# A change to a kernel

A Trainium2 kernel in raw Bass. Each change is traced through the code before it is run; then its result is given, and at the end why.

## The inputs

From the reference program:

~~~python
D_MODEL = 1024
BATCH = 1
SEQ = 512
DEPTH = 1
DEC_BATCH = 8
DEC_SEQ = 1
PAST_LEN = 2048
PAGE_SIZE = 128
M_HEADS = 4
M_HEAD_DIM = 128
M_WIDTH = M_HEADS * M_HEAD_DIM
M_CONV = 4
M_CHUNK = 64
A_HEADS = 8
A_KV_HEADS = 2
A_HEAD_DIM = 64
A_WIDTH = A_HEADS * A_HEAD_DIM
A_GROUP = A_HEADS // A_KV_HEADS
A_SCALE = A_HEAD_DIM ** -0.5
CMP_STRIDE = 16
CMP_BLOCK = 2 * CMP_STRIDE
CMP_HIDDEN = A_HEAD_DIM
SEL_BLOCK = 64
N_SEL = 16
WINDOW = 512
Q_BLOCK = 128
R_HEADS = 8
R_HEAD_DIM = 64
R_WIDTH = R_HEADS * R_HEAD_DIM
R_DECAY_RANK = 64
R_A_RANK = 64
R_GATE_RANK = 128
R_COLS = 3 * R_WIDTH + R_DECAY_RANK + R_A_RANK + R_GATE_RANK
LN_X_EPS = 64e-5
D_FF = ((-(-8 * D_MODEL // 3)) + 255) // 256 * 256
IN_SPLITS = (2 * M_WIDTH, M_WIDTH, M_WIDTH, 2 * M_HEADS,
             A_WIDTH, 6 * A_KV_HEADS * A_HEAD_DIM, 3 * A_HEADS,
             R_COLS, 3 * D_MODEL)
IN_COLS = sum(IN_SPLITS)
RMS_EPS = 1e-6
NEG = -1e30
FORCE = 1e9
~~~

The reference program's inputs, by name, type and shape:

~~~text
x_prompt: float32 [1, 512, 1024]
x_sample: float32 [8, 1, 1024]
cache_cmp_k: float32 [1, 160, 128, 2, 64]
cache_cmp_v: float32 [1, 160, 128, 2, 64]
cache_slc_k: float32 [1, 160, 128, 2, 64]
cache_slc_v: float32 [1, 160, 128, 2, 64]
cache_win_k: float32 [1, 8, 512, 2, 64]
cache_win_v: float32 [1, 8, 512, 2, 64]
state_mlstm_conv: float32 [1, 8, 3, 1024]
state_mlstm_C: float32 [1, 8, 4, 128, 128]
state_mlstm_n: float32 [1, 8, 4, 128]
state_mlstm_m: float32 [1, 8, 4]
state_rwkv_shift: float32 [1, 8, 1, 1792]
state_rwkv: float32 [1, 8, 8, 64, 64]
page_table: int32 [8, 16]
norm1_g: float32 [1, 1024]
w_in: float32 [1, 1024, 8224]
mlstm_if_bias: float32 [1, 2, 4]
mlstm_conv_w: float32 [1, 4, 1024]
mlstm_conv_b: float32 [1, 1024]
nsa_cmp_pe: float32 [1, 2, 32, 64]
nsa_cmp_w1: float32 [1, 2, 2048, 64]
nsa_cmp_w2: float32 [1, 2, 64, 64]
rwkv_mu: float32 [1, 1792]
rwkv_w0: float32 [1, 512]
rwkv_w2: float32 [1, 64, 512]
rwkv_a0: float32 [1, 512]
rwkv_a2: float32 [1, 64, 512]
rwkv_g2: float32 [1, 128, 512]
rwkv_k_k: float32 [1, 512]
rwkv_k_a: float32 [1, 512]
rwkv_r_k: float32 [1, 8, 64]
rwkv_ln_g: float32 [1, 512]
rwkv_ln_b: float32 [1, 512]
w_branch_m: float32 [1, 512, 1024]
w_branch_a: float32 [1, 512, 1024]
w_branch_r: float32 [1, 512, 1024]
w_out: float32 [1, 1024, 1024]
norm2_g: float32 [1, 1024]
w_gate_up: float32 [1, 1024, 5632]
w_down: float32 [1, 2816, 1024]
final_norm_g: float32 [1024]
~~~

## The kernel

This version passes the check below. Parts that the changes do not touch are left out, as marked.

~~~python
from contextlib import ExitStack
import concourse.bass as bass
from concourse import mybir
import numpy as np
F32 = mybir.dt.float32
I32 = mybir.dt.int32
ALU = mybir.AluOpType
ACT = mybir.ActivationFunctionType
AX = mybir.AxisListType
D, T, NS = 1024, 512, 8
TOK = T + NS
HALF = TOK // 2
KT = D // 128
MH, MD = 4, 128
NPAGE, PAGE = 16, 128
# ... lines 16 to 62 left out
    at, cols, out = 0, {}, []
# ... lines 64 to 68 left out
def block_selector():
    e = np.zeros((128, NPAGE, 2, 64))
# ... lines 71 to 80 left out
class Counts:
# ... lines 82 to 96 left out
    def moved(self, name, *index, lane=""):
        return self._add(f"moved_{name}{lane}", (name, *index), 16)
# ... lines 99 to 103 left out
    def at(self, *name):
        key, value = self.known[name] if self.known else ("pe_steps", 1)
        return self.sem(key), value
def v3(ap, a):
    return ap.rearrange("p (a n) -> p a n", a=a)
def build(nc, io, known, phases):
    ctx = ExitStack()
    with ctx:
        counts = Counts(nc, ctx, known)
        sem, step, tile_done, moved, so_far, at = (counts.sem, counts.step, counts.tile_done, counts.moved,
                                                   counts.so_far, counts.at)
# ... lines 115 to 121 left out
        gate_rows = nc.dram_tensor("gate_rows", (24, 128, TOK), F32).ap()
# ... lines 123 to 125 left out
        ring = sb("ring", RING * 1024)
# ... lines 127 to 200 left out
        def spill_act(act, i, bank):
            if i:
                act.wait_ge(*at("gate_out", i - 1))
            nc.scalar.activation(halves(gst[:, :]), pair(bank), ACT.Sigmoid).then_inc(*step("act", "g_sig", i))
            act.wait_ge(*so_far("act"))
            act.dma_start(gate_rows[i], gst[:, :]).then_inc(*moved("gate_out", i))
# ... lines 207 to 1111 left out
        UNITS = [(qt, g, br) for qt in range(4) for g in range(2) for br in range(2)]
        KB = [(i, kb) for i, (qt, g, br) in enumerate(UNITS) for kb in range(qt + 1)]
# ... lines 1114 to 1162 left out
        def gates_in(p, i):
            if i >= 2:
                p.wait_ge(*at("b_merged", i - 2))
            p.wait_ge(*at("gate_out", GATE_ORDER.index(BRANCHES[i])))
            p.dma_start(GIN[i % 2], gate_rows[GATE_ORDER.index(BRANCHES[i])]).then_inc(*moved("gate_in", i, lane=i % 2))
        XP = Pb[0].rearrange("p j n -> p (j n)").rearrange("p (kv j l n) -> p kv j l n", kv=2, j=2, l=16)
        HBANK = (3, 4, 6, 7)
        class Attn:
            def pe(pe):
# ... lines 1172 to 1177 left out
                for i, br in enumerate((3, 5)):
                    for st in range(4):
                        ins = nc.tensor.transpose(PS[:, i, st * 128:(st + 1) * 128], KV[:, br, st * 128:(st + 1) * 128], id128)
# ... lines 1181 to 1222 left out
                def scores(i):
                    qt, g, br = UNITS[i]
# ... lines 1225 to 1228 left out
                    for j in range(4):
                        ins = nc.tensor.matmul(PS[:, j, 0:W], Q[q, j, qt * 128:W], KV[q, (2, 4)[br], 0:W], start=True, stop=True)
                    ins.then_inc(*step("pe", "sc_ps", i))
                scores(0)
                for i, (qt, g, br) in enumerate(UNITS):
                    if g == 0 and br == 0:
# ... lines 1235 to 1241 left out
                    if br == 0:
# ... lines 1243 to 1246 left out
                    for kb in range(qt + 1):
# ... lines 1248 to 1253 left out
                        ins = nc.tensor.matmul(PS[:, o, :], VR2[:, br, kb, :], PTb[n % 2], start=False, stop=br == 1 and kb == qt)
                        ins.then_inc(*step("pe", "pv", n))
                pe.wait_ge(*so_far("pe"))
            def act(act):
# ... lines 1258 to 1268 left out
                for i, (qt, g, br) in enumerate(UNITS):
                    if g == 0 and br == 0:
# ... lines 1271 to 1290 left out
                    if br == 1:
# ... lines 1292 to 1295 left out
            def dve(v):
# ... lines 1297 to 1317 left out
                def cmp(qt):
# ... lines 1319 to 1359 left out
                for i, (qt, g, br) in enumerate(UNITS):
                    if g == 0 and br == 0:
                        cmp(qt)
# ... lines 1363 to 1367 left out
                    h = 8 * (br + 1) + 4 * g
# ... lines 1369 to 1378 left out
                            v.wait_ge(*at("pt_ps", n))
                            if n >= 2:
                                v.wait_ge(*at("pv", n - 2))
                            nc.vector.tensor_copy(PTb[n % 2], PS[:, 4, :]).then_inc(*step("dve", "pt", n))
                        stall_dve(v, stall_kb(i, kb))
            def pool(p):
                p.dma_start(w1d.rearrange("p kv j l h -> p (kv j l h)"), io["w1d"]).then_inc(*moved("w1d"))
                p.dma_start(w1.rearrange("p kv l j h -> p (kv l j h)"), io["w1"]).then_inc(*moved("w1"))
                p.dma_start(ped, io["pe"]).then_inc(*moved("ped"))
                p.dma_start(w2, io["w2"]).then_inc(*moved("w2"))
                p.wait_ge(*at("a_evac", 9))
                p.dma_start(io["o_kv"], KVr).then_inc(*moved("kv_out"))
                p.wait_ge(*at("table"))
                key_pages(p, 0, 1)
                for i in range(2):
                    gates_in(p, i)
                for b in range(NS):
                    p.dma_start(io["o_winp"][b], io["win"][:, b, :, 1:512].rearrange("p k n -> k p n")).then_inc(*moved("win_out"))
                for i in range(2, 16):
                    gates_in(p, i)
                p.wait_ge(*at("win_out"))
                p.wait_ge(*at("kv_out"))
        a = KEEP
        NSLOT = 23
        WIN = [Qr[:, i * 512:(i + 1) * 512] for i in range(2)]
        HIDS = take(512)
        HID, HSGs = HIDS[:, 0:256], HIDS[:, 256:512]
        KCs = take(128)
        QD = take(NS * 8).rearrange("p (b h) -> p b h", b=NS)
        SC_ = take(NSLOT * 64).rearrange("p (s n) -> p s n", s=NSLOT)
        VCs = take(NS * 128).rearrange("p (b f) -> p b f", b=NS)
        MXs, SMs = take(192), take(192)
        MXT = take(1)
        DGm = take(192)
        GBs = take(192)
        spent = w1d.rearrange("p kv j l h -> p (kv j l h)")
        ONEW = spent[:, 2048:4096].rearrange("p (k b f) -> p k b f", k=2, b=NS)
        BSEL = spent[:, 0:2048].rearrange("p (g n) -> p g n", g=NPAGE)
        OH = spent[:, 0:1024]
        PGRP = take(16)
        RANK, RSEL = take(NBLK), take(NBLK)
        TOP8 = take(8)
        ADDT = take(16)
        ADD = take(256).rearrange("p (g n) -> p g n", g=NPAGE)
        G24D = take(192)
        VPw = [ap.rearrange("p (g f) -> p g f", g=4) for ap in (
            Qr[:, 1024:1536], Qr[:, 1536:2048], KVr[:, 0:512], KVr[:, 512:1024], SGe[:, 0:512], HIDS, *WIN)]
        base = TOP - 4680 - KT * TOK - TOK - 128 - 2 * NPAGE * 384
        assert a <= base and base + NPAGE * 384 >= attn_end
        PG = [region(base + x * NPAGE * 384, NPAGE * 384).rearrange("p (g k n) -> p g k n", g=NPAGE, k=3) for x in (1, 0)]
        tab = region(TOP - 4680 - KT * TOK - TOK - 128, 128).bitcast(I32)
        VP = [PG[i // 3].rearrange("p g k n -> p (g k n)")[:, i % 3 * 2048:(i % 3 + 1) * 2048].rearrange("p (g f) -> p g f", g=NPAGE)
              for i in range(6)] + [xn[:, i * 2048:(i + 1) * 2048].rearrange("p (g f) -> p g f", g=NPAGE) for i in range(2)]
        VORDER = (6, 7, 0, 1, 2, 3, 4, 5)
        LAST_GATE = max(f for f, (kind, _) in enumerate(FILL_ITEMS) if kind == "gate")
        assert a <= TOP - 4680, a
        SLOTS = {"sel": (0, 17), "win": (17, 22), "cmp": (22, 23)}
        def page(queue, b, pg):
            n_pool = io["pages"].shape[0]
            return bass.ds(queue.value_load(tab[0:1, b * NPAGE + pg:b * NPAGE + pg + 1], min_val=0, max_val=n_pool - 1), 1)
        def key_pages(queue, b, lane):
            if b >= 2:
                queue.wait_ge(*at("s_sc_ps", b - 2))
                queue.wait_ge(*at("s_hid_ps", b - 2))
            for pg in range(lane, NPAGE, 2):
                queue.dma_start(PG[b % 2][:, pg], io["pages"][page(queue, b, pg)].rearrange("a p k n -> p (a k) n")).then_inc(
                    *moved("pages", b, lane, lane=2 * lane + b % 2))
        def value_pages(queue, b, lane):
            if b < 6:
# ... lines 1448 to 1454 stand in the diff
        class Sample:
            def pe(pe):
                pe.wait_ge(*at("g24d"))
                ins = nc.tensor.matmul(PS[:, 7, 0:192], C("ones")[0:24, :], G24D[0:24, :], start=True, stop=True)
                ins.then_inc(*step("pe", "gb_ps"))
                for i, kv in enumerate((3, 5)):
                    for b in range(NS):
                        ins = nc.tensor.transpose(PS[0:1, 3 + 2 * i + b // 4, b % 4 * 128:b % 4 * 128 + 128], KV[:, kv, T + b:T + b + 1], id128)
                ins.then_inc(*step("pe", "new_v_ps"))
                pe.wait_ge(*at("new_v"))
                pe.wait_ge(*at("gb"))
                pe.wait_ge(*at("qd"))
                for b in range(NS + 2):
                    if b < NS:
                        p_ = PG[b % 2]
                        for lane in range(2):
                            pe.wait_ge(*at("pages", b, lane))
                        if b >= 1:
                            pe.wait_ge(*at("s_x", b - 1))
                        for kv in range(2):
                            for l in range(8):
                                ins = nc.tensor.matmul(PS[:, kv, 0:256], w1[:, kv, l, :, :].rearrange("p j h -> p (j h)"),
                                                       p_[:, :, kv, l * 16:(l + 1) * 16], start=l == 0, stop=l == 7)
                        ins.then_inc(*step("pe", "s_hid_ps", b))
                    if b >= 2:
                        c = b - 2
                        pe.wait_ge(*at("s_kvc", c))
                        if c >= 1:
                            pe.wait_ge(*at("s_cmp_scores", c - 1))
                        ins = nc.tensor.matmul(PS[0:127, 6, 0:8], KCs[:, 0:127], QD[:, c, :], start=True, stop=True)
                        ins.then_inc(*step("pe", "s_cmp_ps", c))
                    if 1 <= b <= NS:
                        c = b - 1
                        pe.wait_ge(*at("s_x", c))
                        if c >= 1:
                            pe.wait_ge(*at("s_hid_parts", c - 1))
                        for kv in range(2):
                            for g in range(2):
                                for j in range(2):
                                    n = g * 128 + j
                                    ins = nc.tensor.matmul(PS[64 * g:64 * g + 64, 7, kv * 128:kv * 128 + 127], id128[:, 64 * j:64 * j + 64],
                                                           HALVES[c % 2][kv][:, n:n + 127], start=j == 0, stop=j == 1)
                        ins.then_inc(*step("pe", "s_hc_ps", c))
                    if b < NS:
                        if b >= 1:
                            pe.wait_ge(*at("s_scores", b - 1))
                        for pg in range(NPAGE):
                            ins = nc.tensor.matmul(PS[:, 2, pg * 8:pg * 8 + 8], p_[:, pg, 2, :], QD[:, b, :], start=True, stop=True)
                        nc.tensor.matmul(PS[0:1, 2, 128:136], KV[:, 2, T + b:T + b + 1], QD[:, b, :], start=True, stop=True)
                        pe.wait_ge(*at("win", b))
                        for i in range(4):
                            nc.tensor.matmul(PS[:, 2, 136 + i * 8:144 + i * 8], WIN[b % 2][:, i * 128:(i + 1) * 128], QD[:, b, :], start=True, stop=True)
                        ins = nc.tensor.matmul(PS[0:1, 2, 168:176], KV[:, 4, T + b:T + b + 1], QD[:, b, :], start=True, stop=True)
                        ins.then_inc(*step("pe", "s_sc_ps", b))
                    if 1 <= b <= NS:
                        c = b - 1
                        pe.wait_ge(*at("s_hid", c))
                        if c >= 1:
                            pe.wait_ge(*at("s_kvc", c - 1))
                        for g in range(2):
                            q = slice(64 * g, 64 * g + 64)
                            nc.tensor.matmul(PS[q, 3, 0:127], w2[q, 0:64], HID[q, 0:127], start=True, stop=True)
                        for g in range(2):
                            q = slice(64 * g, 64 * g + 64)
                            ins = nc.tensor.matmul(PS[0:127, 4 + g, 0:64], HID[q, 128:255], w2[q, 64:128], start=True, stop=True)
                        ins.then_inc(*step("pe", "s_kvc_ps", c))
                def softmax(br):
                    pe.wait_ge(*at("s_max", br))
                    ins = nc.tensor.transpose(PS[0:64, 0, 0:128], MXs[:, 0:64], id128)
                    ins.then_inc(*step("pe", "s_maxt_ps", br))
                    pe.wait_ge(*at("s_maxd", br))
                    ins = nc.tensor.matmul(PS[:, 1, 0:64], C("ones")[0:64, :], DGm[0:64, 0:64], start=True, stop=True)
                    ins.then_inc(*step("pe", "s_maxb_ps", br))
                    pe.wait_ge(*at("s_sum", br))
                    ins = nc.tensor.matmul(PS[:, 2, 0:64], C("ones"), SMs[:, 0:64], start=True, stop=True)
                    ins.then_inc(*step("pe", "s_sum_ps", br))
                pe.wait_ge(*at("s_cmp_scores", NS - 1))
                softmax("cmp")
                pe.wait_ge(*at("pgrp"))
                ins = nc.tensor.matmul(PS[0:16, 3, 0:NBLK], PGRP, C("covers"), start=True, stop=True)
                ins.then_inc(*step("pe", "rank_ps"))
                pe.wait_ge(*at("rsel"))
                ins = nc.tensor.transpose(PS[0:32, 4, 0:16], RSEL[0:16, 0:32], id128[0:16, 0:16])
                ins.then_inc(*step("pe", "addt_ps"))
                pe.wait_ge(*at("addt"))
                pe.wait_ge(*at("blocksel"))
                for pg in range(NPAGE):
                    ins = nc.tensor.matmul(PS[:, 3, pg * 16:pg * 16 + 16], BSEL[0:32, pg, :], ADDT[0:32, :], start=True, stop=True)
                ins.then_inc(*step("pe", "add_ps"))
                softmax("sel")
# ... lines 1545 to 1554 stand in the diff
                        nc.tensor.matmul(out[pg % 4], SC_[:, pg, o], VP[b][:, pg, :], start=pg < 4, stop=False, tile_position=(0, 32 * (pg % 4)))
                    for i in range(4):
                        nc.tensor.matmul(out[i], SC_[:, 17 + i, o], VPw[b][:, i, :], start=False, stop=i == 3, tile_position=(0, 32 * i))
                    nc.tensor.matmul(out[0], SC_[0:1, 16, o], ONEW[0:1, 0, b, :], start=False, stop=True, tile_position=(0, 0))
                    nc.tensor.matmul(out[1], SC_[0:1, 21, o], ONEW[0:1, 1, b, :], start=False, stop=True, tile_position=(0, 32))
                    ins = nc.tensor.matmul(out[2], SC_[0:127, 22, o], VCs[0:127, b, :], start=False, stop=True, tile_position=(0, 64))
                    ins.then_inc(*step("pe", "s_pv", b))
                for x in range(2):
                    pe.wait_ge(*at("s_o", x))
                    for b in range(4 * x, 4 * x + 4):
                        ins = nc.tensor.matmul(PS[:, 5, b * 8:b * 8 + 8], OH[:, b * 128:b * 128 + 128],
                                               C("fold")[:, b % 4 * 8:b % 4 * 8 + 8], start=True, stop=True)
                ins.then_inc(*step("pe", "s_o_ps"))
                pe.wait_ge(*so_far("pe"))
            def act(act):
                for b in range(NS + 1):
                    if b < NS:
                        act.wait_ge(*at("s_hid_ps", b))
                        if b >= 2:
                            act.wait_ge(*at("s_hc_ps", b - 2))
                        for kv in range(2):
                            nc.scalar.copy(HALVES[b % 2][kv].rearrange("p (g s n) -> p g s n", g=2, s=NPAGE),
                                           PS[:, kv, 0:256].rearrange("p (s g n) -> p g s n", g=2, s=NPAGE)).then_inc(*step("act", "s_x", b))
                    if b >= 1:
                        act.wait_ge(*at("s_hc_ps", b - 1))
                        if b >= 2:
                            act.wait_ge(*at("s_kvc_ps", b - 2))
                        for kv in range(2):
                            src = PS[:, 7, kv * 128:kv * 128 + 127]
                            nc.scalar.activation(HID[:, kv * 128:kv * 128 + 127], src, ACT.Identity, bias=PEB[:, kv:kv + 1]).then_inc(*step("act"))
                            nc.scalar.activation(HSGs[:, kv * 128:kv * 128 + 127], src, ACT.Sigmoid, bias=PEB[:, kv:kv + 1]).then_inc(*step("act", "s_hid_parts", b - 1))
                for br in ("cmp", "sel", "win"):
# ... lines 1587 to 1597 stand in the diff
                nc.vector.tensor_tensor(G24D[0:24, :].rearrange("p (r b h) -> p r b h", r=3, b=NS),
                                               g24[0:24, T:TOK].unsqueeze(1).unsqueeze(3).broadcast_to([24, 3, NS, 8]),
                                               id128[0:24, 0:24].rearrange("p (r h) -> p r h", r=3).unsqueeze(2).broadcast_to([24, 3, NS, 8]),
                                               ALU.mult).then_inc(*step("dve", "g24d"))
                nc.vector.memset(QD, 0.0).then_inc(*step("dve"))
                v.wait_ge(*so_far("dve"))
                for g in range(2):
                    q = slice(64 * g, 64 * g + 64)
                    nc.vector.tensor_copy(QD[q, :, 4 * g:4 * g + 4], Q[q, :, T:TOK].rearrange("p j b -> p b j")).then_inc(*step("dve", "qd"))
                v.wait_ge(*at("gb_ps"))
                nc.vector.tensor_copy(GBs, PS[:, 7, 0:192]).then_inc(*step("dve", "gb"))
                v.wait_ge(*at("new_v_ps"))
                nc.vector.tensor_copy(ONEW[0:1].rearrange("p k b f -> p (k b f)").rearrange("p (a n) -> p a n", a=4), PS[0:1, 3:7, :]).then_inc(*step("dve", "new_v"))
                for b in range(NS + 2):
                    if b >= 2:
                        c = b - 2
                        v.wait_ge(*at("s_cmp_ps", c))
                        nc.vector.tensor_scalar(SC_[0:127, 22, c * 8:c * 8 + 8], PS[0:127, 6, 0:8], SCALE, None, ALU.mult).then_inc(*step("dve", "s_cmp_scores", c))
                    if b < NS:
                        o = slice(b * 8, b * 8 + 8)
                        v.wait_ge(*at("s_sc_ps", b))
                        nc.vector.tensor_scalar(SC_[:, 0:16, o], PS[:, 2, 0:128].rearrange("p (s h) -> p s h", s=16), SCALE, None, ALU.mult).then_inc(*step("dve"))
                        nc.vector.tensor_scalar(SC_[0:1, 16, o], PS[0:1, 2, 128:136], SCALE, None, ALU.mult).then_inc(*step("dve"))
                        nc.vector.tensor_scalar(SC_[:, 17:21, o], PS[:, 2, 136:168].rearrange("p (s h) -> p s h", s=4), SCALE, None, ALU.mult).then_inc(*step("dve"))
                        nc.vector.tensor_scalar(SC_[0:1, 21, o], PS[0:1, 2, 168:176], SCALE, None, ALU.mult).then_inc(*step("dve", "s_scores", b))
                    if 1 <= b <= NS:
                        c = b - 1
                        v.wait_ge(*at("s_hid_parts", c))
                        nc.vector.tensor_tensor(v3(HID, 2)[:, :, 0:127], v3(HID, 2)[:, :, 0:127], v3(HSGs, 2)[:, :, 0:127], ALU.mult).then_inc(*step("dve", "s_hid", c))
                        v.wait_ge(*so_far("dve"))
                        v.wait_ge(*at("s_kvc_ps", c))
                        nc.vector.tensor_copy(KCs[:, 0:127], PS[:, 3, 0:127]).then_inc(*step("dve"))
                        nc.vector.tensor_copy(v3(VCs[0:127, c, :], 2), PS[0:127, 4:6, 0:64]).then_inc(*step("dve", "s_kvc", c))
                v.wait_ge(*so_far("dve"))
                nc.vector.tensor_scalar(SC_[:, 17, :], SC_[:, 17, :], C("first"), None, ALU.add).then_inc(*step("dve"))
                v.wait_ge(*so_far("dve"))
                def softmax(br, gate):
                    a_, b_ = SLOTS[br]
                    n = b_ - a_
                    S = SC_[:, a_:b_, :]
                    nc.vector.tensor_reduce(MXs[:, 0:64], S.rearrange("p s n -> p n s"), AX.X, ALU.max).then_inc(*step("dve", "s_max", br))
                    v.wait_ge(*so_far("dve"))
                    v.wait_ge(*at("s_maxt_ps", br))
                    nc.vector.tensor_reduce(MXT[0:64, :], PS[0:64, 0, 0:128], AX.X, ALU.max).then_inc(*step("dve"))
                    v.wait_ge(*so_far("dve"))
                    nc.vector.tensor_scalar(DGm[0:64, 0:64], id128[0:64, 0:64], MXT[0:64, :], None, ALU.mult).then_inc(*step("dve", "s_maxd", br))
                    v.wait_ge(*so_far("dve"))
                    v.wait_ge(*at("s_maxb_ps", br))
                    nc.vector.tensor_tensor(S, S, PS[:, 1, 0:64].unsqueeze(1).broadcast_to([128, n, 64]), ALU.subtract).then_inc(*step("dve", "s_sub", br))
                    v.wait_ge(*so_far("dve"))
                    v.wait_ge(*at("s_exp", br))
                    nc.vector.tensor_reduce(SMs[:, 0:64], S.rearrange("p s n -> p n s"), AX.X, ALU.add).then_inc(*step("dve", "s_sum", br))
                    v.wait_ge(*so_far("dve"))
                    v.wait_ge(*at("s_sum_ps", br))
                    nc.vector.reciprocal(SMs[:, 64:128], PS[:, 2, 0:64]).then_inc(*step("dve"))
                    v.wait_ge(*so_far("dve"))
                    if br == "cmp":
                        nc.vector.tensor_tensor(MXs[:, 64:128], SC_[:, 22, :], SMs[:, 64:128], ALU.mult).then_inc(*step("dve"))
                        v.wait_ge(*so_far("dve"))
                        nc.vector.tensor_reduce(PGRP, MXs[:, 64:128].rearrange("p (g j) -> p g j", j=4), AX.X, ALU.add).then_inc(*step("dve", "pgrp"))
                        v.wait_ge(*so_far("dve"))
                    nc.vector.tensor_tensor(SMs[:, 64:128], SMs[:, 64:128], GBs[:, gate * 64:(gate + 1) * 64], ALU.mult).then_inc(*step("dve"))
                    v.wait_ge(*so_far("dve"))
                    nc.vector.tensor_tensor(S, S, SMs[:, 64:128].unsqueeze(1).broadcast_to([128, n, 64]), ALU.mult).then_inc(*step("dve", "s_p"))
                    v.wait_ge(*so_far("dve"))
                softmax("cmp", 0)
                r = slice(0, 16)
                v.wait_ge(*at("rank_ps"))
                nc.vector.tensor_copy(RANK[r, :], PS[r, 3, 0:NBLK]).then_inc(*step("dve"))
                v.wait_ge(*so_far("dve"))
                nc.vector.memset(RANK[r, 0:1], 1e9).then_inc(*step("dve"))
                v.wait_ge(*so_far("dve"))
                nc.vector.memset(RANK[r, NBLK - 2:NBLK], 1e9).then_inc(*step("dve"))
                v.wait_ge(*so_far("dve"))
                for _ in range(2):
                    nc.vector.max(TOP8[r, :], RANK[r, :]).then_inc(*step("dve"))
                    v.wait_ge(*so_far("dve"))
                    nc.vector.match_replace(RSEL[r, :], TOP8[r, :], RANK[r, :], -3e38).then_inc(*step("dve"))
                    v.wait_ge(*so_far("dve"))
                    nc.vector.tensor_copy(RANK[r, :], RSEL[r, :]).then_inc(*step("dve"))
                    v.wait_ge(*so_far("dve"))
                nc.vector.tensor_scalar(RSEL[r, :], RANK[r, :], -1e37, NEG, ALU.is_gt, ALU.mult).then_inc(*step("dve", "rsel"))
                v.wait_ge(*so_far("dve"))
                v.wait_ge(*at("addt_ps"))
                nc.vector.tensor_copy(ADDT[0:32, :], PS[0:32, 4, 0:16]).then_inc(*step("dve", "addt"))
                v.wait_ge(*so_far("dve"))
                v.wait_ge(*at("add_ps"))
                nc.vector.tensor_copy(ADD, PS[:, 3, 0:256].rearrange("p (g n) -> p g n", g=NPAGE)).then_inc(*step("dve"))
                v.wait_ge(*so_far("dve"))
                S4 = SC_[:, 0:16, :].rearrange("p s (g j) -> p s g j", j=4)
                for j in range(4):
                    nc.vector.tensor_tensor(S4[:, :, :, j], S4[:, :, :, j], ADD, ALU.add).then_inc(*step("dve"))
                v.wait_ge(*so_far("dve"))
# ... lines 1691 to 1697 stand in the diff
                for g in range(2):
                    q = slice(64 * g, 64 * g + 64)
                    nc.vector.tensor_copy(YA[q, :, T:TOK], O[q, :, 4 * g:4 * g + 4].rearrange("p b j -> p j b")).then_inc(*step("dve", "ya"))
            def pool(p):
                p.dma_start(BSEL[0:32].rearrange("p g n -> p (g n)"), io["blocksel"]).then_inc(*moved("blocksel"))
                p.wait_ge(*at("qd"))
                for b in range(NS):
                    if b >= 1:
                        key_pages(p, b, 1)
                    if b >= 2:
                        p.wait_ge(*at("s_sc_ps", b - 2))
                    p.dma_start(WIN[b % 2], io["win"][:, b, 0, :]).then_inc(*moved("win", b, lane=b % 2))
                for b in VORDER:
                    value_pages(p, b, 1)
        a = 0
        a = KT * TOK
        SG = [take(TOK) for _ in range(2)]
        PR = [take(TOK) for _ in range(2)]
        X2r = take(KT * TOK)
        X2 = tiles(X2r, KT)
        SQ2 = take(KT * TOK)
        assert a < TOP - 4680
        GA_IN = tiles(region(14560, KT * TOK), KT)
        class Merge:
            def pe(pe):
                for m in range(8):
                    if m >= 4:
                        pe.wait_ge(*at("gated", m - 4))
                    product(pe, start["merge"] + m, m % 4, YA, kts=4)
                for m in range(8):
                    if m == 0:
                        pe.wait_ge(*at("merged"))
                    if m >= 4:
                        pe.wait_ge(*at("x2", m - 4))
                    product(pe, start["out"] + m, m % 4, MG)
                pe.wait_ge(*so_far("pe"))
            def act(act):
                squares_act(act, "norm2", X2, SQ2t, range(KT), "x2")
            def dve(v):
                for m in range(8):
                    v.wait_ge(*at("gate_a_in", m))
                    v.wait_ge(*at("tile", start["merge"] + m))
                    nc.vector.tensor_tensor(halves(PR[m % 2]), pair(m % 4), halves(GA_IN[:, m, :]), ALU.mult).then_inc(*step("dve", "gated", m))
                    v.wait_ge(*so_far("dve"))
                    nc.vector.tensor_tensor(MG[:, m, :], MG[:, m, :], PR[m % 2], ALU.add).then_inc(*step("dve", "merged"))
                v.wait_ge(*so_far("dve"))
                v.wait_ge(*at("x_again"))
                for m in range(8):
                    v.wait_ge(*at("tile", start["out"] + m))
                    nc.vector.tensor_tensor(halves(X2[:, m, :]), pair(m % 4), halves(X2[:, m, :]), ALU.add).then_inc(*step("dve", "x2", m))
                    if m:
                        add_square(v, "norm2", SQ2t, m - 1)
                add_square(v, "norm2", SQ2t, KT - 1)
            def pool(p):
                for m in range(8):
                    p.dma_start(GA_IN[:, m, :], gate_rows[16 + m]).then_inc(*moved("gate_a_in", m, lane=m))
                p.dma_start(X2r, io["x"]).then_inc(*moved("x_again"))
        SQ2t = tiles(SQ2, KT)
        UNITS_F = ([("up", i) for i in range(12)] + [("down", p) for p in range(4)]
                   + [("up", i) for i in range(12, FT)] + [("down", 4 + p) for p in range(4)])
        DOWN_K = (6, 5)
        LASTN = len(UNITS_F) - 1
        XT = SQ2.rearrange("p (s k n) -> p s k n", s=4, k=4)
        HB = region(14560, 7 * 6 * HALF).rearrange("p (s j n) -> p s j n", s=7, j=6)
        UPW = [region(25480, 2048), ring[:, 0:2048], ring[:, 2048:4096]]
        SUMW = [region(33220 + 2304 * x, 2304) for x in range(2)]
        E1 = [region(x * HALF, HALF) for x in range(2)]
        U2, U3 = region(2 * HALF, HALF), region(3 * HALF, HALF)
        GTF = [region(2080 + x * 1040, TOK) for x in range(2)]
        SGF = [region(2080 + x * 1040 + TOK, TOK) for x in range(2)]
        DWN = [region(27528 + 768 * x, 768) for x in range(7)] + [region(4160, 768)]
        def blocks(n):
            kind, i = UNITS_F[n]
            if kind == "up":
                raw = [UPW[i % 3][:, x * 512:(x + 1) * 512] for x in range(4)]
                own = [SUMW[n % 2][:, x * 512:(x + 1) * 512] for x in range(4)]
            else:
                w = DOWN_K[i // 4] * 128
                a11, a12, a21, a22 = (DWN[4 * (i % 2) + x][:, 0:w] for x in range(4))
                raw = [a11, a12, a21, a22]
                own = [SUMW[n % 2][:, x * 768:x * 768 + w] for x in range(2)] + [a21, SUMW[n % 2][:, 1536:1536 + w]]
            return raw, own
        def factors(n):
            kind, i = UNITS_F[n]
            (a11, a12, a21, a22), (s1, s2, s3, s4) = blocks(n)
            if kind == "up":
                b11, b21, b22 = XN[:, 0:4, 0:HALF], XN[:, 4:8, 0:HALF], XN[:, 4:8, HALF:TOK]
                t1, t2, t3, t4 = (XT[:, x] for x in range(4))
            else:
                k = DOWN_K[i // 4]
                b11, t3, b21, b22, t1, t2, t4 = (HB[:, x, 0:k] for x in range(7))
            return {1: (a11, b11), 2: (a12, b21), 3: (s4, b22), 4: (a22, t4), 5: (s1, t1), 6: (s2, t2), 7: (s3, t3)}
        def weight_sums(v, n):
            kind, i = UNITS_F[n]
            v.wait_ge(*at("ffn_w", n))
            if n >= 2:
                v.wait_ge(*at("f3", n - 2))
                v.wait_ge(*at("f7", n - 2))
            (a11, a12, a21, a22), (s1, s2, s3, s4) = blocks(n)
            nc.vector.tensor_tensor(s1, a21, a22, ALU.add).then_inc(*step("dve", "f_s1", n))
            v.wait_ge(*so_far("dve"))
            nc.vector.tensor_tensor(s2, s1, a11, ALU.subtract).then_inc(*step("dve", "f_s2", n))
            nc.vector.tensor_tensor(s3, a11, a21, ALU.subtract).then_inc(*step("dve", "f_s3", n))
            v.wait_ge(*so_far("dve"))
            nc.vector.tensor_tensor(s4, a12, s2, ALU.subtract).then_inc(*step("dve", "f_s4", n))
        ORDER_F = (1, 5, 2, 6, 3, 7, 4)
        def bank_f(n, x):
            return (7 * n + ORDER_F.index(x)) % 8
        def product_ps(n, x):
            return PS[:, bank_f(n, x), 0:HALF]
        class Ffn:
            def pe(pe):
                norm_pe(pe, "norm2", SQ2t)
                for n, (kind, i) in enumerate(UNITS_F):
                    of = factors(n)
                    kts = 4 if kind == "up" else DOWN_K[i // 4]
                    def quad(x):
                        q = 7 * n + ORDER_F.index(x) - 8
                        if q >= 0:
                            pe.wait_ge(*at("f_out", q // 7, ORDER_F[q % 7]))
                        w, src = of[x]
                        for k in range(kts):
                            if n == 0 and x == 1:
                                pe.wait_ge(*at("norm2", "out", k))
                            ins = nc.tensor.matmul(product_ps(n, x), w[:, k * 128:(k + 1) * 128], src[:, k, :],
                                                   start=k == 0, stop=k == kts - 1)
# ... lines 1824 to 1916 left out
                        v.wait_ge(*so_far("dve"))
                        b11, b12, b21, b22, t1, t2, t4 = (HB[:, x, j, :] for x in range(7))
                        if not odd:
                            nc.vector.tensor_tensor(t1, b12, b11, ALU.subtract).then_inc(*step("dve", "ht", i, 1))
                        else:
                            nc.vector.tensor_tensor(t2, b22, t1, ALU.subtract).then_inc(*step("dve"))
                            nc.vector.tensor_tensor(b12, b22, b12, ALU.subtract).then_inc(*step("dve"))
                            v.wait_ge(*so_far("dve"))
                            nc.vector.tensor_tensor(t4, b21, t2, ALU.subtract).then_inc(*step("dve", "ht", i, 4))
                    else:
                        m = 2 * (i % 4)
                        x11, x12, x21, x22 = (X2[:, m + a_, b_ * HALF:(b_ + 1) * HALF] for a_ in range(2) for b_ in range(2))
                        nc.vector.tensor_tensor(x11, x11, e1, ALU.add).then_inc(*step("dve"))
                        v.wait_ge(*so_far("dve"))
                        nc.vector.tensor_tensor(x11, product_ps(n, 2), x11, ALU.add).then_inc(*step("dve", "f_out", n, 2))
                        nc.vector.tensor_tensor(x12, product_ps(n, 5), x12, ALU.add).then_inc(*step("dve"))
                        nc.vector.tensor_tensor(x22, product_ps(n, 5), x22, ALU.add).then_inc(*step("dve", "f_out", n, 5))
                        v.wait_ge(*at("f6", n))
                        nc.vector.tensor_tensor(U2, product_ps(n, 6), e1, ALU.add).then_inc(*step("dve", "f_out", n, 6))
                        v.wait_ge(*so_far("dve"))
                        nc.vector.tensor_tensor(x12, x12, U2, ALU.add).then_inc(*step("dve"))
                        v.wait_ge(*so_far("dve"))
                        v.wait_ge(*at("f3", n))
                        nc.vector.tensor_tensor(x12, product_ps(n, 3), x12, ALU.add).then_inc(*step("dve", "f_out", n, 3))
                        if i >= 4:
                            counts.name_last("dve", "x3", m)
                        v.wait_ge(*at("f7", n))
                        nc.vector.tensor_tensor(U3, product_ps(n, 7), U2, ALU.add).then_inc(*step("dve", "f_out", n, 7))
                        v.wait_ge(*so_far("dve"))
                        nc.vector.tensor_tensor(x22, x22, U3, ALU.add).then_inc(*step("dve"))
                        nc.vector.tensor_tensor(x21, x21, U3, ALU.add).then_inc(*step("dve"))
                        v.wait_ge(*so_far("dve"))
                        v.wait_ge(*at("f4", n))
                        nc.vector.tensor_tensor(x21, product_ps(n, 4), x21, ALU.add).then_inc(*step("dve", "f_out", n, 4))
                        counts.name_last("dve", "f_done", n)
                        if i >= 4:
                            counts.name_last("dve", "x3", m + 1)
                            for t in range(m - 1, m + 1):
                                if t >= 0:
                                    add_square(v, "normf", SQ2t, t)
                add_square(v, "normf", SQ2t, KT - 1)
                norm_dve(v, "normf", X2, XN, "gf")
            def pool(p):
                for k in range(0, KT, 2):
                    p.wait_ge(*at("normf", "out", k + 1))
                    o = slice(k * TOK, (k + 2) * TOK)
                    p.dma_start(io["o_y"][:, o], xn[:, o]).then_inc(*moved("y_out"))
                p.wait_ge(*at("y_out"))
        table = {"norm1": Norm1, "rwkv": Rwkv, "mlstm": Mlstm, "attn": Attn, "sample": Sample, "merge": Merge, "ffn": Ffn}
        order = [table[n] for n in phases]
        block = ctx.enter_context(nc.Block())
        def run(eng, name, programs):
            for i, program in enumerate(programs):
                program(eng)
                meet(eng, name, i)
        @block.sync
        def _(sp):
            def sample_pages():
                sp.wait_ge(sem("phase_left"), 3 * 4)
                sp.dma_start(tab[0:1, :], io["table"]).then_inc(*moved("table"))
                sp.wait_ge(*at("table"))
                for b in range(NS):
                    key_pages(sp, b, 0)
                    if b == 0:
                        for g in range(start["fill"], start["merge"]):
                            weights_in(g)
                        sp.wait_ge(sem("phase_left"), 4 * 4)
                for b in VORDER[0:2]:
# ... lines 1985 to 1995 stand in the diff
                    sp.wait_ge(sem("tile_done"), g - RING + 1)
                n = PIECES[g] * 128
                sp.dma_start(ring[:, g % RING * 1024:g % RING * 1024 + n], io["w"][g, :, 0:n]).then_inc(
                    *moved("weights", g, lane=g % RING))
            sp.wait_ge(*at("x"))
            for g in range(start["fill"]):
                weights_in(g)
            sample_pages()
            for g in range(start["merge"] + RING, len(PIECES)):
                weights_in(g)
            for n, (kind, i) in enumerate(UNITS_F):
                if n == 1:
                    sp.wait_ge(sem("tile_done"), len(PIECES))
                if kind == "up":
                    if i >= 3:
                        sp.wait_ge(*at("f4", n - 3 if i < 12 or i >= 15 else n - 7))
                    for x in range(2):
                        sp.dma_start(UPW[i % 3][:, x * 1024:(x + 1) * 1024], io["w_up"][2 * i + x]).then_inc(*moved("ffn_w", n, lane=i % 3))
                else:
                    if i >= 2:
                        sp.wait_ge(*at("f4", n - 2 if i % 4 >= 2 else n - 12))
                    w = DOWN_K[i // 4] * 128
                    for x in (0, 2, 3, 1):
                        sp.dma_start(DWN[4 * (i % 2) + x][:, 0:w], io["w_down"][4 * i + x, :, 0:w]).then_inc(*moved("ffn_w", n, lane=3 + i % 2))
        @block.tensor
        def _(eng):
            run(eng, "pe", [phase.pe for phase in order])
        @block.scalar
        def _(eng):
            run(eng, "act", [phase.act for phase in order])
        @block.vector
        def _(eng):
            run(eng, "dve", [phase.dve for phase in order])
        @block.gpsimd
        def _(eng):
            run(eng, "pool", [phase.pool for phase in order])
        return counts.found
OUTS = {"o_y": (128, KT * TOK), "o_kv": (128, 6 * TOK), "o_winp": (NS, 2, 128, 511),
        "o_conv": (128, 8 * 3 * (1 + NS)), "o_pC": (128, MH * 128), "o_pn": (128, MH), "o_pm": (4, 1),
        "o_sC": (128, NS * MH * 128), "o_sn": (128, MH * NS), "o_sm": (4, NS),
        "o_shift": (128, 14 * (1 + NS)), "o_pS": (128, 256), "o_sS": (128, 2048)}
def pack(i):
    f = np.float32
    A = {k: np.asarray(v) for k, v in i.items()}
    def per_feature(v):
        v = v.reshape(-1, v.shape[-1] // 128, 128)
        return v.transpose(2, 1, 0).reshape(128, -1)
    w_in = A["w_in"][0]
    sizes = (1024, 512, 512, 8, 512, 768, 24, 1792, 3072)
    at = np.concatenate([[0], np.cumsum(sizes)])
    m_qk, m_v, m_o, m_if, a_q, a_kv, a_g, r_c, mer = (w_in[:, at[n]:at[n + 1]] for n in range(9))
    small = np.zeros((D, 128), f)
    small[:, 0:24], small[:, 32:36], small[:, 64:68] = a_g, m_if[:, 0:4], m_if[:, 4:8]
    q = a_q.reshape(D, 2, 4, 64).transpose(0, 2, 1, 3).reshape(D, 512)
    tiles = []
    def add(w):
        k, n = w.shape[0] // 128, w.shape[1] // 128
        t = np.zeros((n, 128, 8, 128), f)
        t[:, :, 0:k] = w.reshape(k, 128, n, 128).transpose(2, 1, 0, 3)
        tiles.append(t)
    def gate(i):
        m, b = GATE_ORDER[i]
        add(mer[:, b * D + m * 128:b * D + m * 128 + 128])
    add(r_c)
    for i in range(7):
        gate(i)
    add(m_o)
    add(m_qk[:, 0:896])
# ... lines 2064 to 2120 left out
    out["win_v"] = A["cache_win_v"][0].reshape(NS, 4, 128, 128).transpose(2, 0, 1, 3)
# ... lines 2122 to 2141 left out
        arrays, io = {}, {}
# ... lines 2143 to 2167 left out
~~~

## The check

Each version is built for the chip and then run in the instruction-level simulator with its race detector on. The run must end, and the outputs must be finite and agree with the reference within bounds. A version can fail by a data race, a semaphore race, a deadlock, NaN or inf, wrong values, a read of memory that it has not written, or a refusal by the build. The simulator fills memory that was never written with NaN and refuses most reads of bytes that still belong to an earlier tile.

## Change 1, to the kernel above

~~~diff
--- before.py
+++ after.py
@@ -1448,7 +1448,7 @@
                 queue.wait_ge(*at("s_sc_ps", NS - 2 + b // 3))
             else:
                 queue.wait_ge(*at("tile", start["fill"] + LAST_GATE))
-            for pg in (range(0, 6), range(6, 11), range(11, NPAGE))[lane]:
+            for pg in range(lane, NPAGE, 2):
                 queue.dma_start(VP[b][:, pg], io["pages_v"][page(queue, b, pg)].rearrange("a p n -> p (a n)")).then_inc(
                     *moved("pages_v", b, lane, lane=NS * lane + b))
         HALVES = [[ap[:, :] for ap in ST], [XS[:, :], US[:, :]]]
@@ -1545,10 +1545,10 @@
                 softmax("win")
                 pe.wait_ge(*at("s_p"))
                 pe.wait_ge(*at("new_v"))
-                for b in range(NS):
+                for b in VORDER:
                     o = slice(b // 4 * 32, b // 4 * 32 + 32)
                     out = [PS[32 * c:32 * c + 32, 6 + b // 4, b % 4 * 128:b % 4 * 128 + 128] for c in range(4)]
-                    for lane in range(3):
+                    for lane in range(2):
                         pe.wait_ge(*at("pages_v", b, lane))
                     pe.wait_ge(*at("windows_v", b))
                     for pg in range(NPAGE):
@@ -1587,11 +1587,6 @@
                     act.wait_ge(*at("s_sub", br))
                     a_, b_ = SLOTS[br]
                     nc.scalar.activation(SC_[:, a_:b_, :], SC_[:, a_:b_, :], ACT.Exp).then_inc(*step("act", "s_exp", br))
-                    if br == "cmp":
-                        for b in VORDER[0:5]:
-                            value_pages(act, b, 2)
-                for b in VORDER[5:]:
-                    value_pages(act, b, 2)
             def dve(v):
                 nc.vector.memset(SC_, NEG).then_inc(*step("dve", "sc_zero"))
                 v.wait_ge(*so_far("dve"))
@@ -1691,7 +1686,7 @@
                 softmax("sel", 1)
                 softmax("win", 2)
                 for x in range(2):
-                    v.wait_ge(*at("s_pv", 4 * x + 3))
+                    v.wait_ge(*at("s_pv", VORDER[5 + 2 * x]))
                     nc.vector.tensor_copy(OH[:, x * 512:(x + 1) * 512], PS[:, 6 + x, :]).then_inc(*step("dve", "s_o", x))
                 v.wait_ge(*at("s_o_ps"))
                 O = PS[:, 5, 0:64].rearrange("p (b h) -> p b h", b=NS)
@@ -1985,11 +1980,14 @@
                     value_pages(sp, b, 0)
                 for g in range(start["merge"], start["merge"] + RING):
                     weights_in(g)
-                for b in VORDER[2:]:
+                for b in VORDER[2:5]:
                     value_pages(sp, b, 0)
                 sp.wait_ge(*at("qd"))
                 sp.wait_ge(*at("s_kvc_ps", NS - 1))
-                for b in range(NS):
+                for b in VORDER[0:5]:
+                    sp.dma_start(VPw[b], io["win_v"][:, b]).then_inc(*moved("windows_v", b, lane=b))
+                for b in VORDER[5:]:
+                    value_pages(sp, b, 0)
                     sp.dma_start(VPw[b], io["win_v"][:, b]).then_inc(*moved("windows_v", b, lane=b))
             def weights_in(g):
                 if g >= RING:
~~~

### Trace

1. The diff, hunk by hunk.
 - `value_pages`: the page split goes from three ranges to `range(lane, NPAGE, 2)`. It touches `VP[b]`, the table reads and semaphores `moved_pages_v` with lane `NS * lane + b`.
 - PE value loop: order `VORDER` instead of 0..7, and `for lane in range(2)`. It touches PSUM banks 6 and 7 and `s_pv`.
 - ACT: both groups of `value_pages(act, b, 2)` go.
 - DVE: the `s_o` waits become `s_pv` of `VORDER[5 + 2 * x]`.
 - SP: pages of `VORDER[2:5]` come first, then windows for `VORDER[0:5]`, then pages and window together for `VORDER[5:]`.

2. Page coverage. Lane 0 gives pages 0,2,..,14 and lane 1 gives 1,3,..,15: eight each, 16 in all, disjoint columns of `VP[b]`. Callers left: SP with lane 0 and pool with lane 1 (`for b in VORDER: value_pages(p, b, 1)`). SP covers `VORDER[0:2]` = 6,7, then `VORDER[2:5]` = 0,1,2, then `VORDER[5:]` = 3,4,5: each sample once. Every byte of each `VP[b]` is written.

3. Semaphores. Lane 0 uses numbers 0..7, lane 1 uses 8..15; numbers 16..23 vanish. Each counts eight DMAs of 16, so 128. Can PE pass a partial count? The Trainium skill's DMA page warns that an intermediate value says nothing about which bytes landed when DMAs share a semaphore. Here `at("pages_v", b, lane)` is named by the eight DMAs under the same index; `known[name]` comes from the recorded counts, whose body (lines 82 to 96) is left out. The key-page loads use the same pattern, naming eight DMAs under one index and waiting for it once. With one issuer per (b, lane) semaphore, and provided the recorded value is the last one, 128, only the full total meets the wait. PE waits lanes 0 and 1, exactly those that exist; a wait on lane 2 would have had no incrementer, and none is left in the printed lines.

4. PE order and accumulation. `VORDER` is (6,7,0,1,2,3,4,5). For b=6: `o` = 32:64, bank 7, columns 256:384. For b=7: columns 384:512. Then b=0..3 in bank 6, and b=4,5 in bank 7 at columns 0:256. `start=pg < 4` opens each quadrant once per sample. On the PSUM page a first matmul clears written-bits over the bank and quadrant, so does b=7's start damage b=6? All of b=6's accumulating matmuls, through `out[2]` with `VCs`, are issued before b=7's, and matmuls complete in program order; only bits are cleared, data stays. The same holds for b=4 after 6 and 7. Within one sample the four starts fall in four different quadrants, and later matmuls accumulate into columns just written. This closes.

5. Is bank 7 free when it is now written first? Its readers were DVE `GBs` (`gb`, waited by PE) and ACT `HID`/`HSGs`; the last is `s_hid_parts` 7, which DVE waits before `s_hid` 7, which PE waits before `s_kvc_ps` 7. Bank 6's last reader is `s_cmp_scores` 7, waited by PE before `softmax("cmp")`. Both banks are clear.

6. DVE reads of the banks. x=0: `VORDER[5]` = 3, so `s_pv` 3, which in the new order follows 6,7,0,1,2,3. Bank 6 holds 0..3 and is complete; PE then writes bank 7 for 4 and 5, so does DVE collide? DVE reads `PS[:, 6, :]`, another bank. x=1: `VORDER[7]` = 5, the last sample; bank 7 holds 4..7, all done. With the old constants x=1 would have waited for 7, the second sample; the edit matches. `OH` overlaps `BSEL`, but PE's reads of `BSEL` ended at `add_ps`, waited by DVE long before. PE's `OH` reads wait `s_o`.

7. SP order and storage reuse. `VP[0..2]` are in `PG[0]` and `VP[3..5]` in `PG[1]`. The wait `s_sc_ps`, `NS - 2 + b // 3`, is 6 for b=0..2 and 7 for b=3..5. The last key reads from `PG[0]` are b=6 and from `PG[1]` b=7; `s_hid_ps` of the same sample precedes `s_sc_ps` on PE. Moving 3,4,5 later cannot loosen this. Samples 6 and 7 wait `tile` of `LAST_GATE`, unchanged.

8. Windows earlier than pages 3..5. Do they lose a guard? The windows still follow `qd` and `s_kvc_ps` 7. `VPw[5]` is `HIDS`: PE's last `HID` read is before `s_kvc_ps` 7, and DVE's `HSGs` read is before `s_hid` 7. `VPw[6]`, `VPw[7]` are `WIN`, last read at `s_sc_ps` 6 and 7, earlier on PE. The pool's `WIN` writes were waited as `win`, b=7, by PE before that. `VPw[0..1]` are parts of `Qr` whose reader is the `qd` copy; both `qd` copies are covered if the name keeps the last step. `VPw[2..3]` lie in `KVr` columns 0:1024, branches 0 and 1 (520 columns each); PE reads branches 2 to 5 here, and the output DMA `kv_out` is waited by pool before leaving Attn, with SP at `phase_left` 4*4. The skipped page waits, `s_sc_ps` 7, are implied by `s_kvc_ps` 7. The guards stand. Each window has its own lane b and each is issued once.

9. Deadlock. SP blocks at `s_kvc_ps` 7 before pages 3,4,5. PE reaches that from key pages, `win` and DVE/ACT steps only; the value loop is later. SP's lane-0 key pages have all been issued by then. Pool's key and window loads precede its value loads. ACT no longer needs to issue anything, and its remaining chain is `s_sub` to `s_exp`. PE order 6,7,0.. matches both queues' issue order, and SP gives window 3 right after pages 3. The merge weights issued before only need `tile_done`; that code is unmoved. No cycle.

10. Removed ACT block. Its waits were `s_sc_ps` and `tile`, only guards for its own DMAs. Does PE lose ordering with the exponentials? PE waits `s_p` from DVE, and DVE waits `s_exp` for each branch. If ACT leaves early, could a later phase overwrite `tab` or `VP` under unfinished DMAs? All value DMAs are waited by PE before it leaves; `tab` reads precede those DMAs on their queues. `meet`'s body is left out, but its call is unchanged.

11. New SP and pool DMAs: HBM to SBUF copies of whole 128-partition pages, the form already printed; `tab` is waited by SP and, in Attn, by pool through `table`. SP value loads rise from 112 to 128 and pool's by 24; a register limit is not shown.

12. Weighing. The riskiest access is DVE's copy of bank 7 after the reordered samples, closed by the wait on `s_pv` of `VORDER[7]` = 5, the last sample. The second is the window write over `HIDS` and `WIN`, closed by `s_kvc_ps` of `NS - 1`. No fault is found; the forecast is a pass, with small doubt from the left-out counting code.

Verdict before the run: it passes the check (chance of passing: 92 in 100).

### Result

The version failed with a data race.

~~~text
RaceCondition: Single-core race (core 0)
READ(gate_rows) without proper synchronization with prior op WRITE(gate_rows) that updates moved_gate_out to 384, but this READ only waited on moved_gate_out >= 368. Both are SDMA packets (numbered per (queue, engine) ring, over the whole run, in the order their producers registered them): prior is packets on HWDGE queue of Activation (qActDynamicHW) engines 0,1,2,3,4,5,6,7,8,9,10,11,12,13,14,15 (#23 on engine 0); current is packets on SWDGE queue 0 (qPoolDynamic) engines 0,1,2,3,4,5,6,7,8,9,10,11,12,13,14,15 (#194 on engine 0): different DMA queues, and nothing but a waited semaphore orders p [cut]
Prior Instruction I-9382 : ACT DMACopy wait:S[act_steps]>=288 out=[dt.float32@gate_rows_set+1530880:[[520, 128], [1, 520]]] in=[dt.float32@gst_set:[[520, 128], [1, 520]]] queue=qActDynamicHW mode=Copy oob_is_err=True cce_op=AluOpType.bypass single_packet=False ant_dge_precooked=True  update:S[moved_gate_out]+=16
Current Instruction I-14299 :  PL DMACopy out=[dt.float32@arena_set+18200:[[37900, 128], [1, 520]]] in=[dt.float32@gate_rows_set+1530880:[[520, 128], [1, 520]]] queue=qPoolDynamic mode=Copy oob_is_err=True cce_op=AluOpType.bypass single_packet=False ant_dge_precooked=False  update:S[moved_gate_a_in7]+=16
~~~

## Trying a fix

The message sets the ACT write of `gate_rows` against the pool read that fills `GA_IN`. Offset 1530880 is 23 * 128 * 520, so both touch row 23: `spill_act` with i = 23, and `gate_rows[16 + m]` with m = 7. The write raises `moved_gate_out` to 384; the read is covered only to 368, since ACT waits for `gate_out` 22 before issuing 23. Nothing printed waits for 23. In the kernel before, lane-2 value DMAs likely followed it on ACT's rings, and their strongly ordered increments, waited by PE, carried its completion. Removing `value_pages(act, b, 2)` and the lane-2 wait broke that cover. Merge's pool needs the full 384 before reading row 23. A wait there guards the reader directly and keeps the two-lane split. `gates_in` already waits for its own rows.

~~~diff
--- before.py
+++ after.py
@@ -1745,4 +1745,5 @@
                 add_square(v, "norm2", SQ2t, KT - 1)
             def pool(p):
+                p.wait_ge(*at("gate_out", 23))
                 for m in range(8):
                     p.dma_start(GA_IN[:, m, :], gate_rows[16 + m]).then_inc(*moved("gate_a_in", m, lane=m))
~~~

Pool now waits for `moved_gate_out` at 384 before any `GA_IN` load, so the write of row 23 has landed; rows 16 to 22 are covered by the chain of waits in `spill_act`. The name is recorded by that function, and ACT issues the write without needing Merge, so no cycle arises. The remaining risk is another ACT-queue transfer in left-out lines that leaned on the removed lane-2 completions and was hidden by this first race. A pass is likely. Chance of passing: 88 in 100.

The patched version passed the check.

The run confirms that the added `p.wait_ge(*at("gate_out", 23))` ends the race and that no second fault shows in the simulator; the patched version was not run on a chip. It cures the fault and keeps the two-lane split. It gives up a possible overlap: the reads for m = 0 to 6 also wait for row 23. A wait on `at("gate_out", 16 + m)` inside the loop would avoid that. That other ACT loads covered the row before rests on left-out lines, as "likely" marks.

## Why change 1 failed

The deciding rule is that only a waited semaphore orders two DMA queues, as the message says. The Trainium skill's DMA page adds that a semaphore increment lands only after every earlier write from that SDMA engine, and 128 partitions put the spill and each page load on all 16. That likely protected the read before the change. A chip could read stale bytes in row 23; the time between the two DMAs is not shown.

The trace in hindsight. Step 10 went wrong. It held that the removed block's waits were "only guards for its own DMAs" and examined only `tab`, `VP` and the exponentials. It never asked what the deleted PE wait on lane 2 had also established: that earlier ACT-queue writes had landed. No step visited `p.dma_start(GA_IN[:, m, :], gate_rows[16 + m])` in `Merge.pool`. `gates_in` waits for `gate_out` before reading the same DRAM tensor, and `spill_act` waits only for `i - 1`. `GATE_ORDER` and `BRANCHES` are left out, so those three printed places raise the question of whether anything waits for the last spill; the message answers it. Step 12 inherits the error: the riskiest access was this read, and neither access it names was at fault.

Step 11 mislabels a count: SP's value loads rise from 8 × 6 = 48 to 64; 112 and 128 are key and value page loads together. The rise of 24 for pool is right. Step 8 passes over `VPw[4]`, which lies in `SGe`; the patched version passed with that window load as it was.

To carry over. When a change takes DMAs off a queue together with the wait for their completion, list the earlier DMA writes on that queue whose landing only that wait proved. Then check that each later access to the written bytes, in later phases too, still follows a wait that proves the write has landed. The wait may be its own or one that it follows through other engines; a wait for the write's own semaphore is the most direct.
